# A change to a kernel

A Trainium2 kernel in Tile for eight cores. Each change is traced through the code before it is run; then its result is given, and at the end why.

## The inputs

From the reference program:

~~~python
D_MODEL = 1024
BATCH = 1
SEQ = 512
DEPTH = 1
SSM_HEADS = 16
SSM_HEAD_DIM = 64
SSM_D_INNER = SSM_HEADS * SSM_HEAD_DIM
SSM_GROUPS = 2
SSM_STATE = 128
SSM_CONV_DIM = SSM_D_INNER + 2 * SSM_GROUPS * SSM_STATE
GDN_HEADS = 8
GDN_HEAD_K = 128
GDN_HEAD_V = 128
GDN_K_DIM = GDN_HEADS * GDN_HEAD_K
GDN_V_DIM = GDN_HEADS * GDN_HEAD_V
GDN_QKV_DIM = 2 * GDN_K_DIM + GDN_V_DIM
CONV_K = 4
CHUNK = 64
FFN_HIDDEN = -(-8 * D_MODEL // (3 * 256)) * 256
EPS = 1e-6
IN_SPLIT_SIZES = (SSM_D_INNER, SSM_CONV_DIM, SSM_HEADS,
                  GDN_QKV_DIM, GDN_V_DIM, GDN_HEADS, GDN_HEADS,
                  D_MODEL, D_MODEL)
IN_DIM = sum(IN_SPLIT_SIZES)
IN_SPLIT_IDX = tuple(int(i) for i in np.cumsum(IN_SPLIT_SIZES)[:-1])
kernel_name = "hybrid_ssd_gdn_gated_merge_block"
_first_inputs = setup_float32
_narrow_inputs = setup_float32
~~~

The reference program's inputs, by name, type and shape, before any split over the cores:

~~~text
x: bfloat16 [1, 512, 1024]
norm_mix_w: bfloat16 [1, 1024]
w_in: bfloat16 [1, 1024, 8736]
ssm_conv_w: bfloat16 [1, 4, 1536]
ssm_conv_b: bfloat16 [1, 1536]
ssm_dt_bias: bfloat16 [1, 16]
ssm_a_log: bfloat16 [1, 16]
ssm_d: bfloat16 [1, 16]
ssm_norm_w: bfloat16 [1, 1024]
gdn_conv_w: bfloat16 [1, 4, 3072]
gdn_a_log: bfloat16 [1, 8]
gdn_dt_bias: bfloat16 [1, 8]
gdn_norm_w: bfloat16 [1, 128]
w_proj_ssm: bfloat16 [1, 1024, 1024]
w_proj_gdn: bfloat16 [1, 1024, 1024]
w_out: bfloat16 [1, 1024, 1024]
norm_ffn_w: bfloat16 [1, 1024]
w_ffn_in: bfloat16 [1, 1024, 5632]
w_ffn_down: bfloat16 [1, 2816, 1024]
final_norm_w: bfloat16 [1024]
~~~

## The kernel

This version passes the check below. Parts that the changes do not touch are left out, as marked.

~~~python
from concourse import mybir, bass
from concourse.alu_op_type import AluOpType as A
from concourse.replica_groups import PhysicalAddress, get_dma_mask_from_physical, logical_to_physical_core_id
F = mybir.ActivationFunctionType
BF = mybir.dt.bfloat16
F32 = mybir.dt.float32
SYNC = mybir.DependencyInfo(mybir.DependencyClass.Sync, mybir.DependencyReason.DATA)
NOSYNC = mybir.DependencyInfo(mybir.DependencyClass.NoSync, mybir.DependencyReason.SCHED_ONLY)
C_ZS, C_XS, C_B, C_C, C_DT = 0, 1024, 2048, 2304, 2560
C_Q, C_K, C_V = 2576, 3600, 4624
C_ZG, C_A, C_BETA = 5648, 6672, 6680
C_GS, C_GG = 6688, 7712
EPS = 1e-6
def input_shard_spec():
    ax = ("core_a", "core_b", "hbm")
    return {
        "ssm_dt_bias": (None, ax),
        "ssm_a_log": (None, ax),
        "ssm_d": (None, ax),
        "gdn_a_log": (None, ax),
        "gdn_dt_bias": (None, ax),
    }
def kernel(tc, ins, outs):
    nc = tc.nc
    V, S, PE, G = nc.vector, nc.scalar, nc.tensor, nc.gpsimd
# ... lines 26 to 28 left out
    def nosync(after, before):
        tc.add_manual_dep(after.ins, before.ins.name, NOSYNC, reason="act table phase")
    with tc.sbuf_pool(name="sb", bufs=1) as sb, tc.psum_pool(name="ps", bufs=1) as ps:
        _n = [0]
        def T(shape, dt=BF, name=None, tag=None, bufs=1):
            _n[0] += 1
            if tag:
                return sb.tile(shape, dt, name=name or f"t{_n[0]}", tag=tag, bufs=bufs)
            return sb.tile(shape, dt, name=name or f"t{_n[0]}")
        def TB(shape, dt=BF, name=None):
            return T(shape, dt, name, tag="two_k", bufs=24)
        def TT(shape=(128, 512), dt=BF):
            return T(list(shape), dt, tag="tmp", bufs=5)
        def P(tag, shape, dt=F32, bufs=2):
            _n[0] += 1
            return ps.tile(shape, dt, name=f"p{_n[0]}", tag=tag, bufs=bufs)
# ... lines 45 to 50 left out
        HS = [128, 128, 96]
        actR = [T([HS[t], 8, 64], name=f"actR{t}") for t in range(3)]
        bcx = nc.dram_tensor("bcx", [8, 64, 512], BF, kind="Internal").ap()
        shared = [bcx] + [t[:] for t in (gsR, ggR, ysR, ygR, x2t, rall, *actR)]
        with tc.collective(replica_groups=[list(range(8))], shared_outs=shared, sems=15) as cc:
            def a2a(dst, src, sem):
                inc = cc.remote_dma_broadcast_einops(dst[:], src[:], remote_sem=cc.sems[sem], rearrange="R p S f -> S p R f")
                cc.wait_inc(cc.sems[sem], inc, acquire=[dst[:]])
            def ag(dst, src, sem, pat):
                inc = cc.remote_dma_broadcast_einops(dst[:], src[:], remote_sem=cc.sems[sem], repeat=pat)
                cc.wait_inc(cc.sems[sem], inc, acquire=[dst[:]])
# ... lines 62 to 85 left out
            def wload(nm, off):
                w[nm] = TB([128, 8, 128], name="w_" + nm)
                nc.sync.dma_start(out=w[nm][:], in_=win[:, :, bass.ds(off, 128)])
# ... lines 89 to 125 left out
            def bload(**kw):
                d = nc.sync.dma_start(**kw)
                if len(bulk) >= 4:
                    tc.add_manual_dep(d.ins, bulk[-4].ins.name, SYNC, reason="bound the queue ahead of the exchanges")
                bulk.append(d)
                return d
# ... lines 132 to 162 left out
            for l in range(1, 7):
                MP = TB([128, 2, 4, 128], name=f"MP{l}")
# ... lines 165 to 172 left out
            S.preload_act_table_set("natural_log_exp_and_others")
            def nv(i):
                return i.rearrange("p a b -> p (a b)")
            ss = T([128, 5], F32, name="ss")
# ... lines 177 to 181 left out
            CW = {"q": 8, "k": 12, "v": 16, "bc": 20, "xs": 26}
            diag, hlast = {}, []
            def mkdiag(nm, eng):
                diag[nm] = T([128, 4, 128], name="dg_" + nm)
                for j in range(4):
                    cw = cols[:, CW[nm] + j:CW[nm] + j + 1]
                    if eng is V:
                        di = V.tensor_scalar(diag[nm][:, j, :], in0=ident[:], scalar1=cw, scalar2=None, op0=A.mult)
                        if hlast:
                            nosync(di, hlast[0])
                    else:
                        G.tensor_scalar(diag[nm][:, j, :], in0=ident[:], scalar1=cw, scalar2=1.0, op0=A.mult, op1=A.mult)
            def sqA(src, o):
                S.activation(junkA[:, 0:src.shape[1]], src, F.Square, accum_out=o)
            def sqV(src, o):
                V.scalar_tensor_tensor(junkV[:, 0:src.shape[1]], in0=src, scalar=1.0, in1=src, op0=A.mult, op1=A.mult, accum_out=o)
            def proj1(pm, nm, k):
                PE.matmul(pm[:], lhsT=w[nm][:, k, :], rhs=hT[:, k, :], start=(k == 0), stop=(k == 7))
            ENG = mybir.EngineType
            with tc.manual_schedule(engines={ENG.PE, ENG.DVE, ENG.Activation}):
# ... lines 202 to 212 left out
                PE.transpose(pc[:, 20:25], brow[:], ident[0:5, 0:5])
                S.activation(lnr[:], ss[:, 0:4], F.Ln, scale=1.0 / 1024, bias=epsc[:, 0:1])
                S.activation(rst[:], lnr[:], F.Exp, scale=-0.5)
                for c in range(4):
                    V.tensor_scalar(dr[c][:], in0=ident[:], scalar1=rst[:, c:c + 1], scalar2=None, op0=A.mult)
                V.tensor_copy(cols[:, 0:25], pc[:, 0:25])
                pab = P("cA", [128, 4, 4])
                pmk = P("mm", [128, 512])
                def hproj(k):
                    for c in range(4):
                        PE.matmul(pab[:, c, :], lhsT=hT[:, k, c * 128:(c + 1) * 128], rhs=wab[:, k, :],
                                  start=(k == 0 and c == 0), stop=(k == 7), skip_group_check=True)
                    proj1(pmk, "k", k)
                for k in range(8):
                    pt = P("cB" if k % 2 else "ms", [128, 4, 128])
                    for c in range(4):
                        PE.matmul(pt[:, c, :], lhsT=xt[c][:, k * 128:(k + 1) * 128], rhs=dr[c][:], start=True, stop=True)
                    if k % 2:
                        S.activation(hT[:, k, :], nv(pt[:]), F.Copy, scale=cols[:, k:k + 1])
                    else:
                        hv = V.tensor_scalar(hT[:, k, :], in0=nv(pt[:]), scalar1=cols[:, k:k + 1], scalar2=None, op0=A.mult)
                    if k >= 3:
                        hproj(k - 3)
# ... lines 236 to 242 left out
            man.__enter__()
            fillq = []
            def fill(n=1):
                for _ in range(n):
                    if fillq:
                        fillq.pop(0)()
            st = {}
            def f_proj(nm, post):
                def f(k):
                    if k == 0:
                        st[nm] = P("mm", [128, 512])
                    proj1(st[nm], nm, k)
                    if k == 7 and post is not None:
                        post(st[nm])
                return [lambda k=k: f(k) for k in range(8)]
            def f_conv(i, nm, post):
                def f(j):
                    if j == 0:
                        st["c" + nm] = P("ms", [128, 512])
                    PE.matmul(st["c" + nm][:], lhsT=diag[nm][:, j, :], rhs=ub[i][:, j:j + 512], start=(j == 0), stop=(j == 3))
                    if j == 3:
                        post(st["c" + nm])
                return [lambda j=j: f(j) for j in range(4)]
            def ucopy(i, pm, eng):
                return (S.copy if eng is S else V.tensor_copy)(ub[i][:, 3:515], pm[:])
            u4 = T([128, 4, 4], F32)
            V.tensor_tensor(u4[:, :, 0:3], pab[:, :, 0:3], bias4[:].unsqueeze(1).to_broadcast([128, 4, 3]), op=A.add)
            u4i = V.tensor_scalar(u4[:, :, 3], in0=pab[:, :, 3], scalar1=-1.0, scalar2=None, op0=A.mult)
            nosync(ucopy(0, pmk, V), u4i)
            mkdiag("bc", V)
            mkdiag("q", G)
            bch = T([128, 1], F32)
            nosync(V.tensor_scalar(bch[:], in0=cols[:, 24:25], scalar1=0.5, scalar2=None, op0=A.mult), hv)
            pbc = P("mm", [128, 256])
            def bcproj(k):
                for hf in range(2):
                    PE.matmul(pbc[hf * 64:(hf + 1) * 64], lhsT=w["bc"][:, k, :], rhs=hT[:, k, hf * 256:(hf + 1) * 256],
                              start=(k == 0), stop=(k == 7), skip_group_check=True)
# ... lines 281 to 283 left out
            S.activation(ab3[:], u4[:], F.Abs)
            S.activation(en3[:], ab3[:], F.Exp, scale=-1.0)
            last_ln = S.activation(l3[:], en3[:], F.Ln, bias=1.0)
            pxt = S.preload_act_table_set("exp_and_others")
            nosync(pxt, last_ln)
            explist = []
            def xact(*a, **kw):
                i = S.activation(*a, **kw)
                nosync(i, pxt)
                explist.append(i)
                return i
            V.scalar_tensor_tensor(sp3[:], in0=u4[:], scalar=0.0, in1=l3[:], op0=A.max, op1=A.add)
            gv = T([128, 3, 4], F32, name="gv")
            V.scalar_tensor_tensor(gv[:], in0=sp3[:, :, 0:3].rearrange("p c h -> p h c"), scalar=-1.0,
# ... lines 298 to 301 left out
            beta = T([128, 4], F32)
            xact(beta[:], sp3[:, :, 3], F.Exp, scale=-1.0)
            late = []
            qf = f_proj("q", lambda pm: late.append(ucopy(1, pm, V)))
            KQ = T([128, 2, 512], name="KQ")
            def tsilu(dst, pcv):
                th = T([128, 512], F32, tag="f2k", bufs=2)
                xact(th[:], pcv[:], F.Tanh, scale=0.5)
                return V.scalar_tensor_tensor(dst, in0=th[:], scalar=1.0, in1=pcv[:], op0=A.add, op1=A.mult)
            for f in f_conv(0, "k", lambda pcv: tsilu(KQ[:, 0, :], pcv)):
                f()
            for k in (6, 7):
# ... lines 314 to 317 left out
            for i, m in enumerate((tri, ones)):
                PE.matmul(pg[:, i, :], lhsT=m[:], rhs=nv(ghi[:]), start=True, stop=False)
                PE.matmul(pg[:, i, :], lhsT=m[:], rhs=nv(glo[:]), start=False, stop=True)
            EG, E = [None] * 2, [None] * 3
            def rows(h, tag):
                pr = P(tag, [128, 4, 128])
                for c in range(4):
                    PE.matmul(pr[:, c, :], lhsT=ghi[:, h, c:c + 1].to_broadcast([128, 128]), rhs=tri[:], start=(c == 0), stop=False,
                              skip_group_check=True)
                    PE.matmul(pr[:, c, :], lhsT=glo[:, h, c:c + 1].to_broadcast([128, 128]), rhs=tri[:], start=False, stop=True,
                              skip_group_check=True)
                return pr
            def decay(h, pr):
                PE.matmul(pr[:], lhsT=ident[:], rhs=neg[:].unsqueeze(1).to_broadcast([128, 4, 128]), start=False, stop=True,
                          skip_group_check=True)
                E[h] = T([128, 4, 128], name=f"E{h}")
                for c in range(4):
                    xact(E[h][:, c, :], pr[:, c, :], F.Exp, bias=ngc[:, h * 4 + c:h * 4 + c + 1])
# ... lines 336 to 340 left out
            V.tensor_tensor(cc3[:, 1, :], cc3[:, 2, :], cc3[:, 0, :], op=A.subtract)
            pr2 = rows(2, "cA")
            decay(2, pr2)
            silus = []
            pls = [None]
            mp1 = []
            def silu(o, i, **kw):
                if pls[0] is None:
                    pls[0] = S.preload_act_table_set("silu_and_others")
                    for a in explist + mp1:
                        nosync(pls[0], a)
                a = S.activation(o, i, F.Silu, **kw)
                nosync(a, pls[0])
                silus.append(a)
                return a
            vT, BT, CT, xsT = (T([128, 512], name=n) for n in ("vT", "BT", "CT", "xsT"))
            zg, zs = T([128, 512], name="zg"), T([128, 512], name="zs")
            pcb = P("ms", [128, 256])
            for j in range(4):
                PE.matmul(pcb[:], lhsT=diag["bc"][:, j, :], rhs=ubc[:, j:j + 256], start=(j == 0), stop=(j == 3))
            xth = T([128, 512], F32, tag="f2k", bufs=2)
            xh, th_ = xth[:, 0:256], xth[:, 256:512]
            xact(xh[:], pcb[:], F.Identity, scale=0.5, bias=bch[:, 0:1])
            xact(th_[:], xh[:], F.Tanh)
            bcs = T([64, 512], name="bcs")
            for f in qf[0:1]:
                f()
            sqk = TT()
            V.tensor_tensor(sqk[:], KQ[:, 0, :], KQ[:, 0, :], op=A.mult)
            AKk, AKq = T([128, 4, 128], name="AKk"), T([128, 4, 128], name="AKq")
            pss = P("cB", [128, 4])
# ... lines 372 to 374 left out
            for c in range(4):
                s_ = slice(c * 128, (c + 1) * 128)
                PE.matmul(pk[:, c], lhsT=KQ[:, 0, s_], rhs=KQ[:, 0, s_], start=True, stop=True)
            for f in qf[1:8]:
                f()
            ex3 = T([128, 3, 12], F32, name="ex3")
            xact(ex3[:], cc3[:], F.Exp)
            sse, rec, Dc, sqs = (T([128, 4], F32) for _ in range(4))
            V.tensor_scalar(sse[:], in0=pss[:], scalar1=4.0 * EPS, scalar2=None, op0=A.add)
            V.reciprocal(rec[:], sse[:])
            V.tensor_tensor(Dc[:], rec[:], beta[:], op=A.mult)
            G.tensor_tensor(sqs[:], sse[:], half[:], op=A.pow)
            for c in range(4):
                akl = V.scalar_tensor_tensor(AKk[:, c], in0=pk[:, c], scalar=Dc[:, c:c + 1], in1=E[2][:, c], op0=A.mult, op1=A.mult)
            def b4(t):
                return t[:].unsqueeze(1).to_broadcast([128, 4, 128])
            M[0] = TT((128, 4, 128))
            V.tensor_tensor(M[0][:], AKk[:], b4(lmask[0]), op=A.mult)
            UT = TB([128, 2, 4, 128], name="UT")
            Ut, Tt = UT[:, 0], UT[:, 1]
            uti = V.tensor_tensor(Ut, M[0][:], b4(ident), op=A.add)
            defer = list(late)
            m1i = V.tensor_tensor(M[1], AKk[:], b4(lmask[1]), op=A.mult)
            nosync(m1i, uti)
            for hf in range(2):
                defer.append(V.scalar_tensor_tensor(bcs[:, hf * 256:(hf + 1) * 256], in0=th_[hf * 64:(hf + 1) * 64], scalar=1.0,
                                                    in1=xh[hf * 64:(hf + 1) * 64], op0=A.add, op1=A.mult))
            ag(bcx, bcs, 14, "R p f -> S R p f")
            bt_ = G.dma_start(out=BT[:], in_=bcx[bass.ds(grp * 2, 2)].rearrange("r p f -> (r p) f"))
            ct_ = G.dma_start(out=CT[:], in_=bcx[bass.ds(grp * 2 + 4, 2)].rearrange("r p f -> (r p) f"))
            for l in range(2, 7):
                mi = (V if l < 4 else G).tensor_tensor(M[l], AKk[:], b4(lmask[l]), op=A.mult)
                if l < 4:
                    defer.append(mi)
            p2 = P("cB", [128, 64], BF)
            PE.transpose(p2[:, 0:5], srow[:], ident[0:5, 0:5])
            PE.transpose(p2[:, 18:35], lrow[:], ident[0:17, 0:17])
            defer.append(V.tensor_copy(cols[:, 26:31], p2[:, 0:5]))
            defer.append(V.tensor_copy(cols[:, 38:55], p2[:, 18:35]))
            def egs(h, tag):
                pr = rows(h, tag)
                EG[h] = T([128, 512], name=f"EG{h}")
                xact(EG[h][:], nv(pr[:]), F.Exp)
                return pr
            pr0, pr1 = egs(0, "cA"), egs(1, "ms")
            decay(0, pr0)
            decay(1, pr1)
            TAG = ("cA", "cB")
            for hf in range(2):
                pt = P(TAG[hf], [128, 2, 128])
                for c in range(2):
                    PE.matmul(pt[:, c], lhsT=Ut[:, hf * 2 + c], rhs=ident[:], start=True, stop=True)
                tti = V.tensor_copy(Tt[:, hf * 2:hf * 2 + 2], pt[:])
            for i_ in defer:
                nosync(i_, tti)
            for f in f_conv(1, "q", lambda pcv: tsilu(KQ[:, 1, :], pcv)):
                f()
            for nm in ("v", "xs"):
                mkdiag(nm, G if nm == "v" else V)
            VK = T([128, 4, 2, 128], name="VK")
            kd, qn = T([128, 4, 128], name="kd"), T([128, 4, 128], name="qn")
            nege, kds = T([128, 4], F32), T([128, 4], F32)
            V.tensor_scalar(nege[:], in0=ex3[:, 0, 8:12], scalar1=-1.0, scalar2=None, op0=A.mult)
            V.tensor_tensor(kds[:], ex3[:, 1, 8:12], Dc[:], op=A.mult)
            dgq = T([128, 4, 128], name="dgq")
            for c in (1, 2, 3):
                G.tensor_scalar(dgq[:, c], in0=ident[:], scalar1=ex3[:, 0, 8 + c:9 + c], scalar2=1.0, op0=A.mult, op1=A.mult)
            qsq = T([128, 512], name="qsq")
            G.tensor_tensor(qsq[:], KQ[:, 1, :], KQ[:, 1, :], op=A.mult)
            fillq += f_proj("v", lambda pm: ucopy(0, pm, S))
            xf = f_proj("xs", lambda pm: ucopy(1, pm, S))
            fillq += xf[0:4]
            fillq += f_conv(0, "v", lambda pcv: silu(vT[:], pcv[:]))
            fillq += xf[4:8]
            zf = f_proj("zs", lambda pm: silu(zs[:], pm[:]))
            fillq += zf[0:3]
            fillq += f_conv(1, "xs", lambda pcv: silu(xsT[:], pcv[:], bias=cols[:, 30:31]))
            fillq += zf[3:8]
            zgi = []
            def zgpost(pm):
                silu(zg[:], pm[:])
                zgi.append(G.tensor_scalar(zg[:], in0=zg[:], scalar1=cols[:, 54:55], scalar2=1.0, op0=A.mult, op1=A.mult))
            fillq += f_proj("zg", zgpost)
            fillq += f_proj("gs", None)
            fillq += f_proj("gg", None)
            pkn = P("ms", [128, 4, 128], BF)
            for c in range(4):
                PE.transpose(pkn[:, c, :], KQ[:, 0, c * 128:(c + 1) * 128], ident[:])
            for c in range(4):
                V.tensor_scalar(VK[:, c, 1, :], in0=pkn[:, c, :], scalar1=nege[:, c:c + 1], scalar2=None, op0=A.mult)
                S.activation(kd[:, c, :], pkn[:, c, :], F.Copy, scale=kds[:, c:c + 1])
            fill(2)
            def ev(ap3, b, odd):
                return ap3.rearrange("p c (n h r) -> p c n h r", h=2, r=b)[:, :, :, odd, :]
            for l in range(1, 7):
                b = 1 << l
                for hf in range(2):
                    hs = slice(hf * 2, hf * 2 + 2)
                    pp = P(TAG[hf], [128, 2, 64])
                    for c in range(2):
                        rhs = Tt[:, hf * 2 + c].rearrange("p (n h r) -> p n h r", h=2, r=b)[:, :, 0, :]
                        PE.matmul(pp[:, c], lhsT=M[l][:, hf * 2 + c], rhs=rhs, start=True, stop=True)
                    cp = S.copy(ev(Pb[l][:, hs], b, 0), pp[:].rearrange("p c (n r) -> p c n r", r=b))
                    if l == 1:
                        mp1.append(cp)
                fill(2)
                for hf in range(2):
                    hs = slice(hf * 2, hf * 2 + 2)
                    ptu = P(TAG[hf], [128, 2, 2, 64])
                    for c in range(2):
                        cg = hf * 2 + c
                        if l < 6:
                            rhs = Pb[l][:, cg].rearrange("p (n h r) -> p n h r", h=2, r=b)[:, :, 0, :]
                            PE.matmul(ptu[:, 0, c], lhsT=Ut[:, cg], rhs=rhs, start=True, stop=True)
                    for c in range(2):
                        cg = hf * 2 + c
                        rhs = Ut[:, cg].rearrange("p (n h r) -> p n h r", h=2, r=b)[:, :, 1, :]
                        PE.matmul(ptu[:, 1, c], lhsT=Pb[l][:, cg], rhs=rhs, start=True, stop=True)
                    if l < 6:
                        tv = ev(Tt[:, hs], b, 0)
                        V.tensor_tensor(tv, ptu[:, 0].rearrange("p c (n r) -> p c n r", r=b), tv, op=A.add)
                    uv = ev(Ut[:, hs], b, 1)
                    V.tensor_tensor(uv, ptu[:, 1].rearrange("p c (n r) -> p c n r", r=b), uv, op=A.add)
                if l == 3:
                    pq = P("ms", [128, 4, 128])
                    for c in range(4):
                        s_ = slice(c * 128, (c + 1) * 128)
                        PE.matmul(pq[:, c], lhsT=KQ[:, 0, s_], rhs=KQ[:, 1, s_], start=True, stop=True)
                    for c in range(4):
                        V.scalar_tensor_tensor(AKq[:, c], in0=pq[:, c], scalar=Dc[:, c:c + 1], in1=E[2][:, c], op0=A.mult, op1=A.mult)
                if l == 5:
                    pbn = P("ms", [128, 4, 128], BF)
                    for c in range(4):
                        PE.transpose(pbn[:, c, :], BT[:, c * 128:(c + 1) * 128], ident[:])
                    Bn = T([128, 4, 128], name="Bn")
                    S.copy(Bn[:], pbn[:])
                if l == 6:
                    pcb = P("ms", [128, 4, 128])
                    for c in range(4):
                        PE.matmul(pcb[:, c, :], lhsT=BT[:, c * 128:(c + 1) * 128], rhs=CT[:, c * 128:(c + 1) * 128], start=True, stop=True)
                    Mh, Cg = [], []
                    for h in range(2):
                        m = T([128, 4, 128], name=f"Mh{h}")
                        V.tensor_tensor(m[:], pcb[:], E[h][:], op=A.mult)
                        Mh.append(m)
                        cg = T([128, 512], name=f"Cg{h}")
                        G.tensor_tensor(cg[:], CT[:], EG[h][:], op=A.mult)
                        Cg.append(cg)
                if l == 2:
                    pqn = P("ms", [128, 4, 128], BF)
                    for c in (1, 2, 3):
                        PE.transpose(pqn[:, c, :], KQ[:, 1, c * 128:(c + 1) * 128], ident[:])
                    S.copy(qn[:, 1:4], pqn[:, 1:4])
                fill(3)
            pxn = P("ms", [128, 4, 2, 64], BF)
            for c in range(4):
                PE.transpose(nv(pxn[:, c]), xsT[:, c * 128:(c + 1) * 128], ident[:])
            xdt, xdec = T([128, 4, 2, 64], name="xdt"), T([128, 4, 2, 64], name="xdec")
            last_sb = V.tensor_tensor(xdt[:], pxn[:], sp3[:, :, 0:2].unsqueeze(3).to_broadcast([128, 4, 2, 64]), op=A.mult)
            last_pool = G.tensor_tensor(xdec[:], xdt[:], ex3[:, 1, 0:8].rearrange("p (h c) -> p c h", h=2).unsqueeze(3).to_broadcast([128, 4, 2, 64]),
                            op=A.mult)
            pvn = P("ms", [128, 4, 128], BF)
            for c in range(4):
                PE.transpose(pvn[:, c, :], vT[:, c * 128:(c + 1) * 128], ident[:])
            for c in range(4):
                V.tensor_scalar(VK[:, c, 0, :], in0=pvn[:, c, :], scalar1=sqs[:, c:c + 1], scalar2=None, op0=A.mult)
            fill(3)
            XW = T([128, 4, 2, 128], name="XW")
            for hf in range(2):
                px = P(TAG[hf], [128, 2, 2, 128])
                for c in range(2):
                    PE.matmul(px[:, c], lhsT=Ut[:, hf * 2 + c], rhs=VK[:, hf * 2 + c], start=True, stop=True)
                if hf == 0:
                    S.copy(XW[:, 0:2], px[:])
                else:
                    V.tensor_copy(XW[:, 2:4], px[:])
            fill(4)
            pst = P("ms", [128, 3, 128])
            for c in range(3):
                PE.matmul(pst[:, c, :], lhsT=Bn[:, c, :], rhs=nv(xdec[:, c]), start=True, stop=True)
            Sm = [None] * 4
            Sm[1] = T([128, 2, 64], name="Sm1")
            S.copy(nv(Sm[1][:]), pst[:, 0, :])
            for c in (1, 2):
                Sm[c + 1] = T([128, 2, 64], name=f"Sm{c + 1}")
                for h in range(2):
                    V.scalar_tensor_tensor(Sm[c + 1][:, h, :], in0=Sm[c][:, h, :], scalar=ex3[:, 2, h * 4 + c:h * 4 + c + 1],
                                           in1=pst[:, c, h * 64:(h + 1) * 64], op0=A.mult, op1=A.add)
            Sg = [None] + [T([128, 128], name=f"Sg{c}") for c in range(1, 4)]
            Ph = T([128, 2, 128], name="Ph")
            pS = P("cA", [128, 128])
            pPh = P("cB", [128, 2, 128])
            PE.matmul(pS[:], lhsT=kd[:, 0], rhs=XW[:, 0, 0], start=True, stop=True)
            for c in (1, 2):
                PE.matmul(pPh[:, c - 1], lhsT=XW[:, c, 1], rhs=kd[:, c], start=True, stop=True)
            S.copy(Sg[1][:], pS[:])
            for c in (1, 2):
                V.scalar_tensor_tensor(Ph[:, c - 1], in0=ident[:], scalar=ex3[:, 2, 8 + c:9 + c], in1=pPh[:, c - 1],
                                       op0=A.mult, op1=A.add)
            pZ = P("cB", [128, 3, 128])
            for c in (1, 2, 3):
                PE.matmul(pZ[:, c - 1], lhsT=XW[:, c, 1], rhs=AKq[:, c], start=True, stop=False)
                PE.matmul(pZ[:, c - 1], lhsT=qn[:, c], rhs=dgq[:, c], start=False, stop=True)
            Z = T([128, 3, 128], name="Z")
            S.copy(Z[:], pZ[:])
            fill(3)
            for c in (1, 2):
                pS_ = P("cA", [128, 128])
                PE.matmul(pS_[:], lhsT=kd[:, c], rhs=XW[:, c, 0], start=True, stop=False)
                PE.matmul(pS_[:], lhsT=Ph[:, c - 1], rhs=Sg[c][:], start=False, stop=True)
                S.copy(Sg[c + 1][:], pS_[:])
                fill(3)
            py = P("ms", [128, 4, 128])
            for c in range(4):
                for h in range(2):
                    o = py[h * 64:(h + 1) * 64, c, :]
                    PE.matmul(o, lhsT=xdt[:, c, h, :], rhs=Mh[h][:, c, :], start=True, stop=(c == 0))
                    if c:
                        PE.matmul(o, lhsT=Sm[c][:, h, :], rhs=Cg[h][:, c * 128:(c + 1) * 128], start=False, stop=True)
            ysum = TT()
            dcf = T([128, 1], F32)
            nosync(V.tensor_copy(dcf[:], dcol[:]), last_sb)
            V.scalar_tensor_tensor(ysum[:], in0=xsT[:], scalar=dcf[:], in1=nv(py[:]), op0=A.mult, op1=A.add)
            ys = T([128, 8, 64], name="ys")
            V.tensor_tensor(nv(ys[:]), ysum[:], zs[:], op=A.mult)
            a2a(ysR, ys, 0)
            po = P("cB", [128, 4, 128])
            for c in range(4):
                PE.matmul(po[:, c, :], lhsT=XW[:, c, 0], rhs=AKq[:, c], start=True, stop=(c == 0))
                if c:
                    PE.matmul(po[:, c, :], lhsT=Sg[c][:], rhs=Z[:, c - 1], start=False, stop=True)
            osq = TT()
            S.activation(osq[:], nv(po[:]), F.Square, scale=0.5)
            pn = P("cA", [128, 512])
            sd128 = T([128, 128], name="sd128")
            V.tensor_scalar(sd128[:], in0=ones[:], scalar1=0.064 * 0.064, scalar2=None, op0=A.mult)
            PE.matmul(pn[:], lhsT=sd128[:], rhs=qsq[:], start=True, stop=False)
            fill(1)
            PE.matmul(pn[:], lhsT=ones[:], rhs=osq[:], start=False, stop=True)
            while fillq:
                fill(1)
            man.__exit__(None, None, None)
            pl = S.preload_act_table_set("natural_log_exp_and_others")
            for a in silus:
                nosync(pl, a)
            def lact(*a, **kw):
                i = S.activation(*a, **kw)
                nosync(i, pl)
                return i
            e1s = {}
            def gate_clamp(nm):
                e1s[nm] = T([128, 512], F32, tag="f2k", bufs=2)
                V.tensor_scalar(e1s[nm][:], in0=st[nm][:], scalar1=-80.0, scalar2=None, op0=A.max)
            def gate_act(nm, dst, sem):
                e1 = e1s[nm]
                lact(e1[:], e1[:], F.Exp, scale=-1.0)
                lact(e1[:], e1[:], F.Ln, bias=1.0)
                sg = T([128, 8, 64], name="sg_" + nm)
                lact(nv(sg[:]), e1[:], F.Exp, scale=-1.0)
                a2a(dst, sg, sem)
            def gate_act1(nm):
                lact(e1s[nm][:], e1s[nm][:], F.Exp, scale=-1.0)
            def gate_ln(nm):
                lact(e1s[nm][:], e1s[nm][:], F.Ln, bias=1.0)
            def gate_sig(nm, dst, sem):
                sg = T([128, 8, 64], name="sg_" + nm)
                lact(nv(sg[:]), e1s[nm][:], F.Exp, scale=-1.0)
                a2a(dst, sg, sem)
            with tc.manual_schedule(engines={ENG.PE, ENG.DVE, ENG.Activation}):
                gate_clamp("gs")
                gate_act1("gs")
                lno = T([128, 512], F32, tag="f2k", bufs=2)
                lact(lno[:], pn[:], F.Ln, scale=1.0 / 128, bias=epsc[:, 1:2])
                Rg = T([128, 512], name="Rg")
                lact(Rg[:], lno[:], F.Exp, scale=-0.5)
                gate_ln("gs")
                sn0 = 46
                ysw = TT((128, 8, 64))
                G.tensor_tensor(ysw[:], ysR[:], cols[:, sn0:sn0 + 8].unsqueeze(2).to_broadcast([128, 8, 64]), op=A.mult)
                sq = TT((128, 8, 64))
                V.tensor_tensor(sq[:], ysR[:], ysR[:], op=A.mult)
                psn = P("ms", [128, 2, 64])
                for g in range(2):
                    for r in range(4):
                        PE.matmul(psn[:, g, :], lhsT=ones[:], rhs=sq[:, g * 4 + r, :], start=(r == 0), stop=(r == 3))
                pxo = P("ms", [128, 8, 64], BF)
                for k in range(8):
                    PE.transpose(pxo[:, k, :], xo[0:64, k * 128:(k + 1) * 128], ident[0:64, 0:64])
                lns = T([128, 2, 64], F32)
                i_ = S.activation(lns[:], psn[:], F.Ln, scale=1.0 / 512, bias=epsc[:, 0:1])
                nosync(i_, pl)
                rs = T([128, 2, 64])
                S.activation(rs[:], lns[:], F.Exp, scale=-0.5)
                gate_sig("gs", gsR, 1)
                yt = TT()
                V.scalar_tensor_tensor(yt[:], in0=nv(po[:]), scalar=0.5, in1=Rg[:], op0=A.mult, op1=A.mult)
                yg = T([128, 8, 64], name="yg")
                V.tensor_tensor(nv(yg[:]), yt[:], zg[:], op=A.mult)
                a2a(ygR, yg, 3)
                ysn = T([128, 2, 4, 64])
                V.tensor_tensor(ysn[:], ysw[:].rearrange("p (g r) f -> p g r f", g=2),
                                rs[:].unsqueeze(2).to_broadcast([128, 2, 4, 64]), op=A.mult)
                gate_clamp("gg")
                gate_act1("gg")
                gate_ln("gg")
                gate_sig("gg", ggR, 2)
# ... lines 681 to 684 left out
            for c in range(4):
                cs = slice(c * 32, c * 32 + 32)
                nosync(V.tensor_copy(quad[cs].rearrange("p (b c) -> p b c", b=4), ident[cs, cs].unsqueeze(1).to_broadcast([32, 4, 32])), last_sb)
            wfr = T([128, 8, 192], name="wfr")
            for gu in range(2):
                for a, b, o in ((256, 320, gu * 64), (320, 352, 128 + gu * 32)):
                    nosync(G.tensor_copy(wfr[:, :, o:o + b - a], wf[:, :, gu, a:b]), zgi[0])
            first = []
            def tproj(wt, rhs, hf, tag):
                pm = P(tag, [128, 4, 64])
                for m in range(4):
                    for k in range(8):
                        mm = hf * 4 + m
                        first.append(PE.matmul(pm[:, m, :], lhsT=wt[:, k, mm * 128:(mm + 1) * 128], rhs=rhs(k), start=(k == 0), stop=(k == 7)))
                return pm
            wd = [[None] * 8 for _ in range(3)]
            dsrc = ins["w_ffn_down"][0].rearrange("(r h) c -> h r c", h=352)
            def wdload(i, gate=None):
                t, r = (0, 2, 1)[i // 8], i % 8
                wd[t][r] = TB([128, 1024], name=f"wd{t}_{r}")
                d = bload(out=wd[t][r][0:HS[t]], in_=dsrc[t * 128:t * 128 + HS[t], r])
                if gate is not None:
                    tc.add_manual_dep(d.ins, gate.ins.name, SYNC, reason="bulk load after the exchange")
# ... lines 708 to 712 left out
            for hf in range(2):
                hs = slice(hf * 4, hf * 4 + 4)
                pS_ = tproj(wps, lambda k: ysn[:, k // 4, k % 4, :], hf, "mm")
                V.tensor_tensor(m1[:, hs], pS_[:], gsR[:, hs], op=A.mult)
            for hf in range(2):
                hs = slice(hf * 4, hf * 4 + 4)
                pG_ = tproj(wpg, lambda k: ygR[:, k, :], hf, "mm")
                V.tensor_tensor(m2[:, hs], pG_[:], ggR[:, hs], op=A.mult)
                if hf == 0:
# ... lines 722 to 727 left out
            def x2res(q):
                hf, m0 = q // 2, q % 2 * 2
                V.tensor_tensor(x2b[q][:], pms[q][:], xoT[:, q * 2:q * 2 + 2, :], op=A.add)
                V.tensor_tensor(sq2[:, q * 2:q * 2 + 2, :], x2b[q][:], x2b[q][:], op=A.mult)
            pms = [P("cA" if i < 2 else "cB", [128, 2, 64]) for i in range(4)]
            def wout(hf, m, ks):
                mm = hf * 4 + m
                for k in ks:
                    PE.matmul(pms[mm // 2][:, mm % 2, :], lhsT=wo[:, k, mm * 128:(mm + 1) * 128], rhs=mg[:, k, :],
                              start=(k == 0 and mm % 2 == 0), stop=(k == 7), skip_group_check=True)
# ... lines 738 to 755 left out
            def xk(k):
                return x2q[k // 2][:, k % 2].rearrange("p r f -> p (r f)")
            fl = []
            rf2 = T([128, 256], name="rf2")
            acts = [TT((128, 8, 64))[0:HS[t]] for t in range(3)]
            def silu(dst, src):
                i_ = S.activation(dst, src, F.Silu)
                nosync(i_, pl2)
                fl.append(i_)
            pts = {t: (P("mm", [128, 512]), P("ms", [128, 512])) for t in (0,)}
            for q in range(4):
                for gu in range(2):
                    for k in (q * 2, q * 2 + 1):
                        x2i = PE.matmul(pts[0][gu][:], lhsT=wf[:, k, gu, 0:128], rhs=xk(k), start=(k == 0), stop=(k == 7))
                if q == 0:
                    for i in range(12, 24):
                        wdload(i, x2i)
                    pr2 = P("ms", [128, 64])
                    for k in range(8):
                        PE.matmul(pr2[:], lhsT=ones[:], rhs=sq2[:, k, :], start=(k == 0), stop=(k == 7))
                    ln2, rr = T([128, 64], F32), T([128, 64], name="rr")
                    i_ = S.activation(ln2[:], pr2[:], F.Ln, scale=1.0 / 1024, bias=epsc[:, 0:1])
                    nosync(i_, pl)
                    e2 = S.activation(rr[:], ln2[:], F.Exp, scale=-0.5)
                    ag(rall, rr, 8, "R p f -> S p R f")
                    pl2 = S.preload_act_table(F.Silu)
                    nosync(pl2, e2)
            pd = [P("cA", [128, 256]) for _ in range(2)]
            for h in range(2):
                for c in range(4):
                    for m in range(2):
                        PE.matmul(pd[h][c * 32:(c + 1) * 32, m * 128:(m + 1) * 128], lhsT=x2b[c][:, m, h * 32:(h + 1) * 32], rhs=ident[:],
                                  start=(m == 0), stop=False, skip_group_check=True)
            for t in (0, 2, 1):
                av = acts[t][:].rearrange("p a b -> p (a b)")
                if t == 2:
                    pc, pq = P("mm", [128, 512]), P("ms", [128, 256])
                    for k in range(8):
                        PE.matmul(pc[:], lhsT=wfr[:, k, 0:128], rhs=xk(k), start=(k == 0), stop=(k == 7))
# ... lines 795 to 816 left out
                else:
                    if t not in pts:
                        pts[t] = P("mm", [128, 512]), P("ms", [128, 512])
                        for gu in range(2):
                            for k in range(8):
# ... lines 822 to 830 left out
            def down(t, r, h):
                for c in range(4):
                    PE.matmul(pd[h][c * 32:(c + 1) * 32], lhsT=actR[t][:, r, h * 32:(h + 1) * 32],
                              rhs=wd[t][r][0:HS[t], c * 256:(c + 1) * 256], start=False, stop=(t == 1 and r == 7), skip_group_check=True)
            pl3 = S.preload_act_table_set("natural_log_exp_and_others")
            for a in fl:
                nosync(pl3, a)
            sfs = []
            def fsq(h):
                jk = TT((128, 256))
                sf = T([128, 1], F32)
                nosync(S.activation(jk[:], pd[h][:], F.Square, accum_out=sf[:]), pl3)
                sfs.append(sf)
            of = [T([128, 256], name=f"of{i}") for i in range(2)]
            def fnorm(h):
                pf = P("ms", [128, 1])
                PE.matmul(pf[:], lhsT=quad[:], rhs=sfs[h][:], start=True, stop=True)
                lf, rfin = T([128, 1], F32), T([128, 1], F32)
                S.activation(lf[:], pf[:], F.Ln, scale=1.0 / 1024, bias=epsc[:, 0:1])
                S.activation(rfin[:], lf[:], F.Exp, scale=-0.5)
                V.scalar_tensor_tensor(of[h][:], in0=pd[h][:], scalar=rfin[:], in1=fwb[:], op0=A.mult, op1=A.mult)
            for t, h in ((0, 0), (2, 0), (0, 1), (1, 0)):
# ... lines 853 to 882 left out
~~~

## The check

Each version is built for the chip and then run in the instruction-level simulator with its race detector on. The run must end, and the outputs must be finite and agree with the reference within bounds. A version can fail by a data race, a semaphore race, a deadlock, NaN or inf, wrong values, a read of memory that it has not written, or a refusal by the build. The simulator fills memory that was never written with NaN and refuses most reads of bytes that still belong to an earlier tile. Tile gives a tile its slot at its first write; tiles of one tag take their slots in the order in which the code first writes them, while other ready work may be reordered; a deadlock over slots is found when the kernel is built.

## Change 1, to the kernel above

~~~diff
--- before.py
+++ after.py
@@ -416,9 +416,7 @@
                 EG[h] = T([128, 512], name=f"EG{h}")
                 xact(EG[h][:], nv(pr[:]), F.Exp)
                 return pr
-            pr0, pr1 = egs(0, "cA"), egs(1, "ms")
-            decay(0, pr0)
-            decay(1, pr1)
+            pr0 = egs(0, "ms")
             TAG = ("cA", "cB")
             for hf in range(2):
                 pt = P(TAG[hf], [128, 2, 128])
@@ -427,8 +425,7 @@
                 tti = V.tensor_copy(Tt[:, hf * 2:hf * 2 + 2], pt[:])
             for i_ in defer:
                 nosync(i_, tti)
-            for f in f_conv(1, "q", lambda pcv: tsilu(KQ[:, 1, :], pcv)):
-                f()
+            pr1 = egs(1, "ms")
             for nm in ("v", "xs"):
                 mkdiag(nm, G if nm == "v" else V)
             VK = T([128, 4, 2, 128], name="VK")
@@ -439,17 +436,18 @@
             dgq = T([128, 4, 128], name="dgq")
             for c in (1, 2, 3):
                 G.tensor_scalar(dgq[:, c], in0=ident[:], scalar1=ex3[:, 0, 8 + c:9 + c], scalar2=1.0, op0=A.mult, op1=A.mult)
-            qsq = T([128, 512], name="qsq")
-            G.tensor_tensor(qsq[:], KQ[:, 1, :], KQ[:, 1, :], op=A.mult)
-            fillq += f_proj("v", lambda pm: ucopy(0, pm, S))
+            vf = f_proj("v", lambda pm: ucopy(0, pm, S))
+            fillq += vf[0:2]
+            fillq += f_conv(1, "q", lambda pcv: tsilu(KQ[:, 1, :], pcv))
+            fillq += vf[2:8]
             xf = f_proj("xs", lambda pm: ucopy(1, pm, S))
             fillq += xf[0:4]
             fillq += f_conv(0, "v", lambda pcv: silu(vT[:], pcv[:]))
             fillq += xf[4:8]
             zf = f_proj("zs", lambda pm: silu(zs[:], pm[:]))
-            fillq += zf[0:3]
+            fillq += zf[0:1]
             fillq += f_conv(1, "xs", lambda pcv: silu(xsT[:], pcv[:], bias=cols[:, 30:31]))
-            fillq += zf[3:8]
+            fillq += zf[1:8]
             zgi = []
             def zgpost(pm):
                 silu(zg[:], pm[:])
@@ -457,13 +455,6 @@
             fillq += f_proj("zg", zgpost)
             fillq += f_proj("gs", None)
             fillq += f_proj("gg", None)
-            pkn = P("ms", [128, 4, 128], BF)
-            for c in range(4):
-                PE.transpose(pkn[:, c, :], KQ[:, 0, c * 128:(c + 1) * 128], ident[:])
-            for c in range(4):
-                V.tensor_scalar(VK[:, c, 1, :], in0=pkn[:, c, :], scalar1=nege[:, c:c + 1], scalar2=None, op0=A.mult)
-                S.activation(kd[:, c, :], pkn[:, c, :], F.Copy, scale=kds[:, c:c + 1])
-            fill(2)
             def ev(ap3, b, odd):
                 return ap3.rearrange("p c (n h r) -> p c n h r", h=2, r=b)[:, :, :, odd, :]
             for l in range(1, 7):
@@ -477,6 +468,9 @@
                     cp = S.copy(ev(Pb[l][:, hs], b, 0), pp[:].rearrange("p c (n r) -> p c n r", r=b))
                     if l == 1:
                         mp1.append(cp)
+                if l == 1:
+                    decay(0, pr0)
+                    decay(1, pr1)
                 fill(2)
                 for hf in range(2):
                     hs = slice(hf * 2, hf * 2 + 2)
@@ -495,14 +489,33 @@
                         V.tensor_tensor(tv, ptu[:, 0].rearrange("p c (n r) -> p c n r", r=b), tv, op=A.add)
                     uv = ev(Ut[:, hs], b, 1)
                     V.tensor_tensor(uv, ptu[:, 1].rearrange("p c (n r) -> p c n r", r=b), uv, op=A.add)
+                if l == 2:
+                    pkn = P("ms", [128, 4, 128], BF)
+                    for c in range(4):
+                        PE.transpose(pkn[:, c, :], KQ[:, 0, c * 128:(c + 1) * 128], ident[:])
+                    for c in range(4):
+                        V.tensor_scalar(VK[:, c, 1, :], in0=pkn[:, c, :], scalar1=nege[:, c:c + 1], scalar2=None, op0=A.mult)
+                        S.activation(kd[:, c, :], pkn[:, c, :], F.Copy, scale=kds[:, c:c + 1])
                 if l == 3:
+                    qsq = T([128, 512], name="qsq")
+                    G.tensor_tensor(qsq[:], KQ[:, 1, :], KQ[:, 1, :], op=A.mult)
                     pq = P("ms", [128, 4, 128])
                     for c in range(4):
                         s_ = slice(c * 128, (c + 1) * 128)
                         PE.matmul(pq[:, c], lhsT=KQ[:, 0, s_], rhs=KQ[:, 1, s_], start=True, stop=True)
                     for c in range(4):
                         V.scalar_tensor_tensor(AKq[:, c], in0=pq[:, c], scalar=Dc[:, c:c + 1], in1=E[2][:, c], op0=A.mult, op1=A.mult)
+                if l == 4:
+                    pqn = P("ms", [128, 4, 128], BF)
+                    for c in (1, 2, 3):
+                        PE.transpose(pqn[:, c, :], KQ[:, 1, c * 128:(c + 1) * 128], ident[:])
+                    S.copy(qn[:, 1:4], pqn[:, 1:4])
                 if l == 5:
+                    pvn = P("ms", [128, 4, 128], BF)
+                    for c in range(4):
+                        PE.transpose(pvn[:, c, :], vT[:, c * 128:(c + 1) * 128], ident[:])
+                    for c in range(4):
+                        V.tensor_scalar(VK[:, c, 0, :], in0=pvn[:, c, :], scalar1=sqs[:, c:c + 1], scalar2=None, op0=A.mult)
                     pbn = P("ms", [128, 4, 128], BF)
                     for c in range(4):
                         PE.transpose(pbn[:, c, :], BT[:, c * 128:(c + 1) * 128], ident[:])
@@ -520,11 +533,6 @@
                         cg = T([128, 512], name=f"Cg{h}")
                         G.tensor_tensor(cg[:], CT[:], EG[h][:], op=A.mult)
                         Cg.append(cg)
-                if l == 2:
-                    pqn = P("ms", [128, 4, 128], BF)
-                    for c in (1, 2, 3):
-                        PE.transpose(pqn[:, c, :], KQ[:, 1, c * 128:(c + 1) * 128], ident[:])
-                    S.copy(qn[:, 1:4], pqn[:, 1:4])
                 fill(3)
             pxn = P("ms", [128, 4, 2, 64], BF)
             for c in range(4):
@@ -533,11 +541,6 @@
             last_sb = V.tensor_tensor(xdt[:], pxn[:], sp3[:, :, 0:2].unsqueeze(3).to_broadcast([128, 4, 2, 64]), op=A.mult)
             last_pool = G.tensor_tensor(xdec[:], xdt[:], ex3[:, 1, 0:8].rearrange("p (h c) -> p c h", h=2).unsqueeze(3).to_broadcast([128, 4, 2, 64]),
                             op=A.mult)
-            pvn = P("ms", [128, 4, 128], BF)
-            for c in range(4):
-                PE.transpose(pvn[:, c, :], vT[:, c * 128:(c + 1) * 128], ident[:])
-            for c in range(4):
-                V.tensor_scalar(VK[:, c, 0, :], in0=pvn[:, c, :], scalar1=sqs[:, c:c + 1], scalar2=None, op0=A.mult)
             fill(3)
             XW = T([128, 4, 2, 128], name="XW")
             for hf in range(2):
@@ -596,7 +599,7 @@
             nosync(V.tensor_copy(dcf[:], dcol[:]), last_sb)
             V.scalar_tensor_tensor(ysum[:], in0=xsT[:], scalar=dcf[:], in1=nv(py[:]), op0=A.mult, op1=A.add)
             ys = T([128, 8, 64], name="ys")
-            V.tensor_tensor(nv(ys[:]), ysum[:], zs[:], op=A.mult)
+            ysi = V.tensor_tensor(nv(ys[:]), ysum[:], zs[:], op=A.mult)
             a2a(ysR, ys, 0)
             po = P("cB", [128, 4, 128])
             for c in range(4):
@@ -624,7 +627,7 @@
             e1s = {}
             def gate_clamp(nm):
                 e1s[nm] = T([128, 512], F32, tag="f2k", bufs=2)
-                V.tensor_scalar(e1s[nm][:], in0=st[nm][:], scalar1=-80.0, scalar2=None, op0=A.max)
+                return V.tensor_scalar(e1s[nm][:], in0=st[nm][:], scalar1=-80.0, scalar2=None, op0=A.max)
             def gate_act(nm, dst, sem):
                 e1 = e1s[nm]
                 lact(e1[:], e1[:], F.Exp, scale=-1.0)
@@ -641,10 +644,10 @@
                 lact(nv(sg[:]), e1s[nm][:], F.Exp, scale=-1.0)
                 a2a(dst, sg, sem)
             with tc.manual_schedule(engines={ENG.PE, ENG.DVE, ENG.Activation}):
-                gate_clamp("gs")
-                gate_act1("gs")
+                nosync(gate_clamp("gs"), ysi)
                 lno = T([128, 512], F32, tag="f2k", bufs=2)
                 lact(lno[:], pn[:], F.Ln, scale=1.0 / 128, bias=epsc[:, 1:2])
+                gate_act1("gs")
                 Rg = T([128, 512], name="Rg")
                 lact(Rg[:], lno[:], F.Exp, scale=-0.5)
                 gate_ln("gs")
~~~

### Trace

1. The hunks in order.
   - `egs(0,"cA")`, `egs(1,"ms")` and both decays become `pr0 = egs(0,"ms")`; `pr1 = egs(1,"ms")` follows the `tti` loop. This touches PSUM tags cA and ms.
   - The q convolution leaves straight-line code for `fillq`, between `vf[0:2]` and `vf[2:8]`. `zs` is split 1/7 instead of 3/5.
   - The `pkn` block and its `fill(2)` go; `pkn` reappears at l==2. Both decays move into l==1.
   - `qsq` moves to l==3, `pqn` from l==2 to l==4, and `pvn` to l==5.
   - `ysi` and the `gate_clamp` return value are new. `gate_clamp("gs")` gets an edge on `ysi`, and `gate_act1("gs")` moves behind the `lno` Ln.

2. The fill queue by hand. It is v0 v1, q0-q3, v2-v7, xs0-3, cv0-3, xs4-7, zs0, cx0-3, zs1-7, zg, gs, gg. Each l takes 2, then 3.
   - l=1: v0 v1 | q0 q1 q2.
   - l=2: q3 v2 | v3 v4 v5.
   - l=3: v6 v7 | xs0 xs1 xs2.
   - l=4: xs3 cv0 | cv1 cv2 cv3.
   - l=5: xs4 xs5 | xs6 xs7 zs0.
   - l=6: cx0 cx1 | cx2 cx3 zs1.
   
   That is 30 items. After the loop come zs2-4, then zs5-7 and zg0, and so on. `while fillq` empties the rest.

3. Is any moved read ahead of its writer?
   - `KQ[:, 1, :]` is written by the `tsilu` in q3, at the first fill of l=2. `qsq` and `pq` read it at l==3 and `pqn` at l==4, all later in the code.
   - `vT` is written by cv3 at the end of l=4, and `pvn` reads it at l==5.
   - `xsT` is written by cx3 at the end of l=6, and `pxn` reads it after the loop.
   - `zs` is written by zs7 in `fill(4)`, well before `ysi`.
   
   `VK[:, c, 1]` and `kd` are filled at l==2 and `VK[:, c, 0]` at l==5, all ahead of the `px` matmuls. `qn[:, 1:4]` is filled at l==4, before `pZ`. `qsq` is read only by the `pn` matmul. Every name has its writer first.

4. `ub[1]` is shared by q and xs. Could the xs copy overwrite it before the q convolution has read it? The copy is posted at xs7, in the second fill of l=5. The last q matmul, q3, is in l=2. The q copy itself is in `late`, emitted with `qf[1:8]` before all of this. `ub[0]` gets v at v7 (l=3), and cv0 reads it at l=4. The tile dependencies then follow the intended order.

5. The ms tag has two slots. Could holding both across the new gap deadlock PE? `pr0` and `pr1` take both.
   - Between them and the l=1 decays, the code allocates only `pt` and `pp` on cA and cB. v0, on mm, comes after the decays.
   - The next ms tile is q0's, in the second fill of l=1. It needs the four `E[0]` activations, which are emitted before it and need `pr0`, `neg` and `ngc`.
   - At l=2, `pkn` needs `pr1` free; its `E[1]` reads are also earlier.
   - At l=3, `pq` needs the q convolution free; its Tanh and vector op came with q3.
   - At l=4, cv0 takes the slot that `pkn` freed, and `pqn` takes that of `pq`, after the AKq products of l=3. cv stays open across `pqn`, giving two live tiles, not three. cv3 then posts its silu.
   - At l=5, `pvn` and `pbn` follow the releases of cv and `pqn`.
   - At l=6, cx0 and `pcb` are both live, cx2 and cx3 need no new slot, and `pxn` comes after both.
   
   Each release precedes its claimant and depends only on earlier work, so no cycle appears.

6. Could moving `pr0` off cA upset the other tags? It removes one claimant from cA. On cB, `p2` is read by copies that the `defer` edges put after `tti`, while the second `pt` needs a cB slot. The other cB slot is that of `pss`, read by `sse`, which does not wait for `tti`, or that of `pk` if `pk` is on cB too. The tag of `pk` is in left-out lines. Its readers, the `akl` products, carry no edge to a later tile, so either tag releases it.

7. Does the long gap break the accumulation in `pr0`? `rows` has `start=(c == 0)` on its first matmul only. The later ones have start=False and overwrite where bits are clear, or add. `decay` then adds with `start=False`. The Trainium skill on PSUM says that ScalarE and VectorE accesses do not change the written bits and that a clearing matmul affects its own bank. With `pr0` and `pr1` live, no other tile has those banks, so the bits stay set. The exp into `EG[h]` must read before `decay` writes: both name the same tile, so the write waits for the read, and a bank conflict is excluded by the same dependency.

8. Activation tables. Could a Tanh or Exp land after the silu table load? `silu` adds edges over `explist + mp1` when first called, which is cv3 in l=4. By then `explist` holds E[0], E[1] (l=1) and the q Tanh (q3, l=2), and `mp1` holds the l=1 copies. No `xact` is called afterwards. `fillq += vf[2:8]` and the conv of v come after q.

9. Operands. The moved instructions keep their operands. `qsq` on GpSimd reads SBUF only. `pvn` and `pkn` are bf16 transposes whose readers are VectorE and ScalarE. The pieces of `pqn` read are 1:4, exactly those transposed. No new tile is added, so no space sum is needed.

10. The gate edits. `gate_clamp("gs")` now waits for `ysi`. Does `ysi` depend on anything behind the clamp? It needs `py`, `dcf`, `xsT` and `zs`, all emitted earlier, so the edge points backwards. Meanwhile `st["gs"]` and `st["gg"]` hold both mm slots. The next mm claimant is `tproj`, after both clamps.
    
    The f2k tag has two slots: k's `th`, `xth`, q's `th`, then `e1s["gs"]`, `lno`, `e1s["gg"]`. The first write order stays clamp, then `lno` Ln. The clamp can claim the slot of `xth`, freed by the `bcs` products, and `lno` that of q's `th`. `e1s["gg"]` needs one of these freed, and `Rg` and `gate_sig("gs")` are earlier. On ScalarE the Ln of `pn` now precedes the Exp of the gate. `pn` needs `qsq` and `osq`, neither of which needs that Exp. In-place Exp, Ln, Exp on `e1s["gs"]` keeps its order, all after `pl`.

11. Weighing. No moved read precedes its writer, no third ms tile is claimed while two wait on later work, and the table edges still cover every Exp and Tanh. The riskiest change is both ms slots being held by `pr0` and `pr1` until l=1, closed by `decay(0, pr0)` and `decay(1, pr1)` standing before the fills that reach q0. The engine set of `man` is left out and carries some residual uncertainty. The forecast is that the version passes.

Verdict before the run: it passes the check (chance of passing: 89 in 100).

### Result

The version passed the check.

## Why change 1 passed

A near version produced NaN or inf:

~~~text
concourse.bass_interp.WorkerFailure: Worker process crashed during simulation: 1 (exit code 1), 2 (exit code 1), 3 (exit code 1), 4 (exit code 1), 5 (exit code 1), 6 (exit code 1), 7 (exit code 1), 8 (exit code 1)
Worker 1 raised bass_rust.NonfiniteError: p188_876 has 65536 nan elements, 100%
(The other workers' errors are in this exception's `raised`, and on stderr.)
~~~

From that version to this one:

~~~diff
--- before.py
+++ after.py
@@ -446,7 +446,7 @@
             fillq += xf[4:8]
             zf = f_proj("zs", lambda pm: silu(zs[:], pm[:]))
-            fillq += zf[0:3]
+            fillq += zf[0:1]
             fillq += f_conv(1, "xs", lambda pcv: silu(xsT[:], pcv[:], bias=cols[:, 30:31]))
-            fillq += zf[3:8]
+            fillq += zf[1:8]
             zgi = []
             def zgpost(pm):
~~~

The easiest place to break is `xsT`. Its only writer is the silu posted when `j == 3` of the `xs` convolution is popped from `fillq`. `PE.transpose(nv(pxn[:, c]), xsT[:, c * 128:(c + 1) * 128], ident[:])` stands straight after the `l` loop. The code decides by a count: six rounds of `fill(2)` and `fill(3)` pop 30 items before `pxn`. That is two fewer than in the kernel before, because the change dropped the early `fill(2)`; it also put four q items in the queue ahead of this convolution.

With `fillq += zf[0:1]` the convolution ends at item 8 + 4 + 4 + 4 + 4 + 1 + 4 = 29, inside the last `fill(3)`. The near version's `zf[0:3]` ends it at item 31, in the `fill(3)` after `pxn`, so the transposes are emitted ahead of the write they need and read an unwritten tile. The simulator fills such memory with NaN.

Its message, `p188_876 has 65536 nan elements, 100%`, fits `pxn` of 128 × 4 × 2 × 64 = 65536 elements. The leading `p` marks a PSUM tile made by `P`, and `pxn` is the only PSUM tile that takes `xsT` directly. The number 188 itself cannot be counted from the printed lines, but the two lines that differ move only the `zs` items 1 and 2 across the `xs` convolution, so no other write is pushed behind `pxn`. The kernel before the change was protected by 6 × 5 + 2 = 32 pops against 27 items.

On a chip. No chip run of this version is shown, and a pass in the simulator leaves that open.

The trace in hindsight. The forecast was right. Steps 2 and 3 decide it: the pop list puts the last `xs` convolution item 29th of 30, and step 3 places it before `pxn`. The trace did not note that the margin is a single item, and step 11 ranked the two ms slots as the riskiest change instead. The pass settles the doubt over those slots and over the f2k order. Steps 6 and 11 left the tag of `pk` and the engine set of `man` to unprinted lines; the result settles both for this build only.

To carry over. When a change moves work into or out of a popped queue such as `fillq`, or drops a `fill`, recount the pops before each read that the queue's items must precede. Compare that count with the index of the last item that writes the tile read.
